# A change to a kernel

A Trainium2 kernel in Tile. Each change is traced through the code before it is run; then its result is given, and at the end why.

## The inputs

From the reference program:

~~~python
D_MODEL = 1024
BATCH = 1
SEQ = 512
DEPTH = 1
CHUNK = 64
MAX_STREAM_CHUNKS = 64
POOL_WINDOWS = (2, 4, 8, 16)
POOL_GROUPS = len(POOL_WINDOWS)
D_POOL = D_MODEL // 2
POOL_GW = D_POOL // POOL_GROUPS
D_CONV = D_MODEL // 2
CONV_WIDTH = 31
N_HEADS = 8
QK_NOPE = 64
QK_ROPE = 32
V_HEAD = 64
Q_LORA = 384
KV_LORA = 256
ROPE_THETA = 10000.0
Q_BLOCK = 128
N_BRANCH = 3
OFF_CONV = D_POOL
OFF_Q = OFF_CONV + 2 * D_CONV
OFF_KV = OFF_Q + Q_LORA
OFF_KR = OFF_KV + KV_LORA
OFF_GATE = OFF_KR + QK_ROPE
D_IN = OFF_GATE + N_BRANCH * D_MODEL
IN_SPLITS = (OFF_CONV, OFF_Q, OFF_KV, OFF_KR, OFF_GATE)
N_EXPERTS = 16
N_GROUPS = 4
EXPERTS_PER_GROUP = N_EXPERTS // N_GROUPS
TOPK_GROUPS = 1
TOP_K = 2
D_EXPERT = 512
MOE_BLOCK = 128
D_PLE = 256
DEEPNORM_ALPHA = (2 * DEPTH) ** 0.25
DEEPNORM_BETA = (8 * DEPTH) ** -0.25
LN_EPS = 1e-5
RMS_EPS = 1e-6
kernel_name = 'hybrid_pool_conv_mla_moe_deepnorm'
~~~

The reference program's inputs, by name, type and shape:

~~~text
x: float32 [1, 512, 1024]
p: float32 [1, 1, 512, 256]
positions: int32 [1, 512]
ln_in_g: float32 [1024]
ln_in_b: float32 [1024]
w_in: float32 [1, 1024, 5280]
b_gate: float32 [1, 3, 1024]
pool_w: float32 [1, 4, 128, 128]
pool_scale: float32 [1, 512]
pool_proj: float32 [1, 512, 1024]
conv_dw: float32 [1, 31, 512]
conv_b: float32 [1, 512]
conv_ln_g: float32 [1, 512]
conv_ln_b: float32 [1, 512]
conv_proj: float32 [1, 512, 1024]
q_norm_g: float32 [1, 384]
w_uq: float32 [1, 384, 768]
kv_norm_g: float32 [1, 256]
w_ukv: float32 [1, 256, 1024]
mla_proj: float32 [1, 512, 1024]
w_out: float32 [1, 1024, 1024]
ln1_g: float32 [1, 1024]
ln1_b: float32 [1, 1024]
w_router: float32 [1024, 16]
router_bias: float32 [16]
exp_w_up: float32 [1, 16, 1024, 1024]
exp_w_down: float32 [1, 16, 512, 1024]
ple_proj: float32 [1, 256, 1024]
ple_gate: float32 [1, 1024, 1024]
ln2_g: float32 [1, 1024]
ln2_b: float32 [1, 1024]
~~~

## The kernel

This version passes the check below. Parts that the changes do not touch are left out, as marked.

~~~python
import itertools
import math
from collections import deque
from contextlib import ExitStack
import concourse.bass as bass
import concourse.tile as tile
from concourse import mybir
from concourse._compat import with_exitstack
from concourse.masks import make_identity
F32 = mybir.dt.float32
F32R = mybir.dt.float32r
BF = mybir.dt.bfloat16
I32 = mybir.dt.int32
AF = mybir.ActivationFunctionType
OP = mybir.AluOpType
AX = mybir.AxisListType
PSUM = bass.MemoryType.PSUM
DRAM = bass.MemoryType.DRAM
P = 128
T = 512
D = 1024
KD = D // P
NT = T // P
NH = 8
E = 16
F = 512
CW = 31
ALPHA = 2.0 ** 0.25
LN_EPS = 1e-5
RMS_EPS = 1e-6
OFF_CONV = 512
OFF_Q = 1536
OFF_GATE = 2208
D_IN = 5280
PLO = (0, 240, 502, 764, 1024)
SCALE = 96 ** -0.5
NEG = -1e30
NU = 13
NV = 10
NR = 8
NS = 6
# ... lines 42 to 44 left out
LA = 3
LE = 15
GB_AT = 11
PLE_AT = (4, 9)
def sl(i, n=P):
    return slice(i * n, (i + 1) * n)
@with_exitstack
def trunk_kernel(ctx: ExitStack, tc: tile.TileContext, a, out, dbg=None):
    nc = tc.nc
    dbg = dbg or {}
    def pool(stack, name, side="left", **kw):
        return stack.enter_context(tc.tile_pool(name=name, bufs=1, side=side, reuse_waits="tile", **kw))
    const = pool(ctx, "const")
    small = pool(ctx, "small")
    ring = pool(ctx, "ring")
    psum = pool(ctx, "psum", space=PSUM)
    dram = pool(ctx, "dram", space=DRAM)
    mix, mrg, late, late2 = ExitStack(), ExitStack(), ExitStack(), ExitStack()
    pers = pool(ctx, "pers")
    gen = pool(mix, "gen")
    right = pool(mrg, "right", side="right")
    h_d = dram.tile([T, D], F32, name="h_d")
    h1_d = dram.tile([T, D], F32, name="h1_d")
    mg_d = dram.tile([D, T], F32, name="mg_d")
    th_d = dram.tile([D, T], F32, name="th_d")
    acc_d = dram.tile([T + P, D], F32, name="acc_d")
    def unit(name, shape, dt=F32R):
        return gen.tile([P] + list(shape), dt, name=name, tag="u", bufs=NU)
    def punit(name, shape, dt=F32R):
        return pers.tile([P] + list(shape), dt, name=name, tag="v", bufs=NV)
    def runit(name, shape, dt=F32R):
        return right.tile([P] + list(shape), dt, name=name, tag="r", bufs=NR)
    def wide(name, n=T, dt=F32):
        return gen.tile([P, n], dt, name=name, tag="s", bufs=NS)
    def keep2k(name, n=T, dt=F32):
        return gen.tile([P, n], dt, name=name, tag="zc", bufs=6)
    def tiny(name, n, bufs=3, dt=F32):
        return small.tile([P, n], dt, name=name, bufs=bufs)
    def acc(name):
        return psum.tile([P, 512], F32, name=name, tag="acc", bufs=4)
    def trp(name, dt=F32):
        return psum.tile([P, 512], dt, name=name, tag="tr", bufs=2)
    def rows(v, i0, n):
        return bass.AP(tensor=v.tensor, offset=v.offset + i0 * P, ap=[[P, n], [1, P]])
    def bcast(v, off, n):
        return bass.AP(tensor=v.tensor, offset=v.offset + off, ap=[[0, P], [1, n]])
    def tok(v, tt, n, w):
        return bass.AP(tensor=v.tensor, offset=v.offset + tt * P * w, ap=[[w, P], [1, n]])
    def wsrc(v, off, ld, nk, ncol):
        return bass.AP(tensor=v.tensor, offset=v.offset + off, ap=[[ld, P], [P * ld, nk], [1, ncol]])
    def split(raw, hi, lo, scale=None):
        if scale is None:
            nc.scalar.activation(hi, raw, AF.Copy)
            nc.vector.tensor_tensor(out=lo, in0=raw, in1=hi.bitcast(F32), op=OP.subtract)
        else:
            nc.scalar.activation(hi, raw, AF.Copy, scale=scale)
            nc.vector.scalar_tensor_tensor(out=lo, in0=raw, scalar=scale, in1=hi.bitcast(F32),
                                           op0=OP.mult, op1=OP.subtract)
    def mm3(o, lhs, rhs, first, last):
        nc.tensor.matmul(o, lhs[0], rhs[0], start=first, stop=False)
        nc.tensor.matmul(o, lhs[0], rhs[1], start=False, stop=False)
        nc.tensor.matmul(o, lhs[1], rhs[0], start=False, stop=last)
    ALL = slice(None)
    def pair(hl, *idx):
        return hl[0][idx], hl[1][idx]
    chunks = []
    ready = {}
    def want(key, name, off, ld, nk, ncol, alloc=None, gains=None):
        chunks.append((key, name, off, ld, nk, ncol, alloc, gains))
# ... lines 114 to 116 left out
    def raw_tile(key, shape):
        return gen.tile([P] + shape, F32, name="raw", tag="raw", bufs=3)
    def next_hl(nk, ncol):
        return [ring.tile([P, nk, ncol], F32R, name=n, tag=n, bufs=3) for n in ("whi", "wlo")]
    def emit_raw(i=None, alloc=None):
        i = len(raws) if i is None else i
        key, name, off, ld, nk, ncol = chunks[i][:6]
        pad = E if key[:2] == ("pg", 0) else 0
        raw = (alloc or raw_tile)(i, [nk, pad + ncol])
        if pad:
            nc.sync.dma_start(raw[:, :, :E], wsrc(a["w_router"], key[2] * 4 * P * E, E, nk, E))
        nc.sync.dma_start(raw[:, :, pad:], wsrc(a[name], off, ld, nk, ncol))
        raws[i] = raw
# ... lines 130 to 144 left out
    def take(key, ahead=2):
        i = next(i for i, c in enumerate(chunks) if c[0] == key)
        while emitted[0] < min(i + 1 + ahead, half_chunks):
            emit_chunk()
        while len(raws) < min(i + 4, half_chunks):
            emit_raw()
        return ready.pop(key)
    def junk(n):
        return gen.tile([P, D], BF, name="jk", tag="fa", bufs=1)[:, :n]
    def layer_stats(x, n):
        s1 = tiny("s1", 1)
        jk = junk(n)
        nc.scalar.activation(jk, x, AF.Copy, accum_out=s1)
# ... lines 158 to 160 left out
        jk = junk(n)
        nc.scalar.activation(jk, x, AF.Square, bias=nm, accum_out=s2)
# ... lines 163 to 167 left out
    def layer_norm(x, g, b, parts=1):
        nm, rs = layer_stats(x, D)
        w = D // parts
        nc.vector.scalar_tensor_tensor(out=x[:, :w], in0=x[:, :w], scalar=nm, in1=g[:, :w], op0=OP.add, op1=OP.mult)
        for i in range(parts):
            c = sl(i, w)
            if i:
                nc.vector.scalar_tensor_tensor(out=x[:, c], in0=x[:, c], scalar=nm, in1=g[:, c],
                                               op0=OP.add, op1=OP.mult)
            nc.vector.scalar_tensor_tensor(out=x[:, c], in0=x[:, c], scalar=rs, in1=b[:, c],
                                           op0=OP.mult, op1=OP.add)
    def load_gb(g, b, alloc):
        r = []
        for n, v in (("lng", g), ("lnb", b)):
            t = alloc(n, [D], F32)
            nc.sync.dma_start(t, bcast(v, 0, D))
            r.append(t)
        return r
    def dump(name, tt, src):
        if name in dbg:
            nc.gpsimd.dma_start(dbg[name][sl(tt), :], src)
    xt = []
    def load_x(tt):
        x = punit("xt", [D], F32)
        nc.sync.dma_start(x, tok(a["x"], tt, D, D))
        xt.append(x)
    load_x(0)
    gb_in = load_gb(a["ln_in_g"], a["ln_in_b"], punit)
    for tt in range(1, NT):
        load_x(tt)
    ident = const.tile([P, P], F32, name="ident")
    make_identity(nc, ident)
    mhalf = const.tile([P, 8], F32, name="mhalf")
    nc.vector.memset(mhalf, -0.5)
    warm = small.tile([P, 1], F32, name="warm", bufs=1)
# ... lines 203 to 214 left out
    def want_qkv(hf):
        want(("uq", hf, 0), "w_uq", 384 * hf, 768, 2, 384, gains=[("q_norm_g", 0), ("q_norm_g", 1)])
        want(("uq", hf, 1), "w_uq", 384 * hf + 2 * P * 768, 768, 1, 384, gains=[("q_norm_g", 2)])
        want(("ukv", hf), "w_ukv", 512 * hf, D, 2, 512, gains=[("kv_norm_g", 0), ("kv_norm_g", 1)])
    def want_gates(br, proj):
        for m in range(KD):
            want(("gl", br, m), "w_in", OFF_GATE + br * D + P * m, D_IN, KD, P)
            if proj and m % 2 == 0:
                want(("pj", br, m // 2), proj, P * m, D, 4, 256)
# ... lines 224 to 235 left out
    def want_ple(q):
        n = PLO[q + 1] - PLO[q]
        for j in range(2):
            want(("pg", q, j), "ple_gate", PLO[q] + 4 * j * P * D, D, 4, n)
        want(("pp", q), "ple_proj", PLO[q], D, 2, n)
    def want_expert(part, e, n):
        nk = 4 if part == "xu" else 2
        for q in range(nk):
            want((part, e, n, q), {"xu": "exp_w_up", "xd": "exp_w_down"}[part],
                 e * 2 * nk * P * D + 2 * q * P * D + 512 * n, D, 2, 512)
    def want_down(e):
        for n in range(2):
            want_expert("xd", e, n)
# ... lines 249 to 261 left out
    def new_T(name, alloc):
        return [[alloc(f"{name}{s}{q}", [2, T]) for q in range(KD // 2)] for s in range(2)]
    def kT_of(hl, k, cols):
        return hl[0][k // 2][:, k % 2, cols], hl[1][k // 2][:, k % 2, cols]
    def transpose_split(src, tt, hl):
        for q in range(4):
            pp = trp("tp")
            for k in range(2):
                nc.tensor.transpose(pp[:, sl(k)], src[:, sl(2 * q + k)], ident)
            split(pp[:, :256].rearrange("p (k c) -> p k c", k=2), hl[0][q][:, :, sl(tt)], hl[1][q][:, :, sl(tt)])
    hT = new_T("hT", unit)
    for tt in range(NT):
# ... lines 274 to 277 left out
    def w_in_tile(o, w, cols=ALL):
        for k in range(KD):
            mm3(o[:, cols], pair(w, ALL, k, ALL), kT_of(hT, k, cols), k == 0, k == KD - 1)
# ... lines 281 to 289 left out
    vr = gen.tile([64, P], F32, name="vr", tag="s", bufs=NS)
# ... lines 291 to 298 left out
    dwr = gen.tile([32, 512], F32, name="dwr", tag="s", bufs=NS)
    nc.sync.dma_start(dwr[:CW, :], bass.AP(tensor=a["conv_dw"].tensor, offset=a["conv_dw"].offset,
                                              ap=[[512, CW], [1, 512]]))
    pos_i = gen.tile([P, NT], I32, name="pos_i", bufs=1)
    nc.sync.dma_start(pos_i, bass.AP(tensor=a["positions"].tensor, offset=a["positions"].offset,
                                       ap=[[1, P], [P, NT]]))
    vec = gen.tile([P, nvec], F32, name="vec", bufs=1)
# ... lines 306 to 308 left out
    vhalf = gen.tile([P, nvec], F32, name="vhalf", bufs=1)
    nc.vector.tensor_scalar(vhalf, vec, 0.5, None, op0=OP.mult)
    dw = gen.tile([P, 4, 32], F32, name="dw", bufs=1)
# ... lines 312 to 316 left out
    def vcol(name, i, half=False):
        c = vo[name] + i
        return (vhalf if half else vec)[:, c:c + 1]
    def conv_tile(key):
        if key in first:
            return first[key][0]
        ps = acc("c1")
        w_in_tile(ps, take(key))
        return ps
# ... lines 326 to 328 left out
        th = wide("th")
        nc.scalar.activation(th, pg, AF.Tanh, scale=0.5)
# ... lines 331 to 346 left out
    def tap(n):
        for _ in range(n):
            next(tap_it, None)
    def conv_norm():
        nrm = []
        for tt in range(NT):
# ... lines 353 to 374 left out
    def zero_acc(zr):
        nc.gpsimd.memset(zr, 0.0)
        for i in range(NT + 1):
            nc.gpsimd.dma_start(acc_d[sl(i), :].rearrange("p (n c) -> p n c", n=2),
                                zr[:, None, :].to_broadcast([P, 2, 512]))
    zero_acc(wide("zr"))
    posf = gen.tile([P, NT], F32, name="posf", bufs=1)
    nc.vector.tensor_copy(posf, pos_i)
    invf = gen.tile([P, 16], F32, name="invf", bufs=1)
    for j in range(16):
        nc.gpsimd.memset(invf[:, j:j + 1], float(10000.0 ** (-j / 16.0)))
    ang = gen.tile([P, NT, 16], F32, name="ang", bufs=1)
    for tt in range(NT):
        nc.vector.tensor_scalar(ang[:, tt, :], invf, posf[:, tt:tt + 1], None, op0=OP.mult)
    cs = gen.tile([P, 2, NT, 16], F32, name="cs", bufs=1)
# ... lines 390 to 393 left out
    for s, (turn, lag) in enumerate(((0.25, 0.5 * math.pi), (0.0, 0.0))):
        kk = gen.tile([P, NT, 16], F32, name="kk", bufs=2)
        nc.vector.tensor_scalar(kk, ang, 1.0 / (2.0 * math.pi), turn, op0=OP.mult, op1=OP.add)
        nc.vector.tensor_scalar(kk, kk, magic, magic, op0=OP.add, op1=OP.subtract)
        rr = gen.tile([P, NT, 16], F32, name="rr", bufs=2)
# ... lines 399 to 405 left out
    cos2 = gen.tile([P, NT, 2, 16], F32, name="cos2", bufs=1)
    sin2 = gen.tile([P, NT, 2, 16], F32, name="sin2", bufs=1)
# ... lines 408 to 411 left out
    def rope(o, x, tt, n):
        c = cos2[:, tt:tt + 1]
        s = sin2[:, tt:tt + 1]
        if n > 1:
            c = c.to_broadcast([P, n, 2, 16])
            s = s.to_broadcast([P, n, 2, 16])
        ta = gen.tile([P, n, 2, 16], F32, name="ropea", tag=f"ropea{n}", bufs=2)
        tb = gen.tile([P, n, 2, 16], F32, name="ropeb", tag=f"ropeb{n}", bufs=2)
        nc.vector.tensor_tensor(out=ta, in0=x, in1=c, op=OP.mult)
        nc.vector.tensor_tensor(out=tb, in0=x, in1=s, op=OP.mult)
        nc.vector.tensor_tensor(out=o[:, :, 0, :], in0=ta[:, :, 0, :], in1=tb[:, :, 1, :], op=OP.add)
        nc.vector.tensor_tensor(out=o[:, :, 1, :], in0=ta[:, :, 1, :], in1=tb[:, :, 0, :], op=OP.add)
    rcnt = gen.tile([P, 16], F32, name="rcnt", bufs=1)
# ... lines 425 to 430 left out
    krot = gen.tile([P, NT, 1, 2, 16], F32, name="krot", bufs=1)
# ... lines 432 to 452 left out
    def latents_T(tt, latq, latk):
        for k in range(5):
            pp = trp("tl")
            src = latq[:, sl(k)] if k < 3 else latk[:, sl(k - 3)]
            nc.tensor.transpose(pp[:, :P], src, ident)
            split(pp[:, :P], cT[k][:, 0, sl(tt)], cT[k][:, 1, sl(tt)])
    for tt in range(NT):
# ... lines 460 to 482 left out
    def pool_map(g):
        ps = acc("pg")
        mm3(ps, pair(pw, ALL, g, ALL), (mh[0][g // 2][:, g % 2, :], mh[1][g // 2][:, g % 2, :]), True, True)
        split(ps, pm[0][g // 2][:, g % 2, :], pm[1][g // 2][:, g % 2, :], vcol("pool_scale", g))
# ... lines 487 to 517 left out
        def heads_T(tt, qa, ka):
            for src, dst in ((qa, qT), (ka, kT)):
                for j in range(2):
                    pp = trp("tqk")
                    for h in range(2):
                        nc.tensor.transpose(pp[:96, sl(h)], src[:, 2 * j + h, :], ident)
                    split(pp[:96, :256].rearrange("p (h c) -> p h c", h=2), dst[j][0][:96, :, sl(tt)],
                          dst[j][1][:96, :, sl(tt)])
        for tt in range(NT):
# ... lines 527 to 530 left out
    def attend(t, h, qp):
# ... lines 532 to 536 left out
        if j == 0 and qp == 0:
            fas[h // 2] = gen.tile([P, T], F32, name="fa", tag="fa", bufs=1)
        fa = fas[h // 2]
        nk = 2 * qp + 2
        ph = [[gen.tile([P, 2, 256], F32R, name=f"pT{s}", tag="pt", bufs=5) for s in range(2)] for _ in range(qp + 1)]
        for s in range(2):
            nc.gpsimd.memset(ph[qp][s][:, 1, 0:P].bitcast(F32), 0.0)
        for qb in (2 * qp, 2 * qp + 1):
            n = P * (qb + 1)
            nn = max(n, 256)
            ps = psum.tile([P, 512], F32, name="sc", tag="sc", bufs=2)
# ... lines 548 to 567 left out
        po = psum.tile([P, 512], F32, name="po", tag="sc", bufs=2)
# ... lines 569 to 581 left out
    def gate(br, m):
        ps = acc("gl")
        w_in_tile(ps, take(("gl", br, m)))
        th = wide("th")
        nc.scalar.activation(th, ps, AF.Tanh, scale=0.5, bias=vcol("b_gate", br * KD + m, True))
        return th
    wp = {}
    def project(br, m, src, th, part):
        if m % 2 == 0:
            wp[br] = take(("pj", br, m // 2))
        py = acc("y")
        for k in range(4):
            mm3(py, pair(wp[br], ALL, k, sl(m % 2)), (src(0, k), src(1, k)), k == 0, k == 3)
        nc.vector.scalar_tensor_tensor(out=th, in0=th, scalar=1.0, in1=py, op0=OP.add, op1=OP.mult)
        if part:
            pt_ = wide("part")
            nc.gpsimd.dma_start(pt_, mg_d[sl(m), :])
            nc.vector.tensor_tensor(out=th, in0=th, in1=pt_, op=OP.add)
    t0 = qkv(0)
    pw = take(("pw",), 0)
    for g in range(4):
        pool_map(g)
    for m in range(KD):
        th = gate(0, m)
        project(0, m, lambda s, k: pm[s][k // 2][:, k % 2, :], th, False)
# ... lines 607 to 609 left out
    t1 = qkv(1)
    for m in range(KD):
        th = gate(1, m)
        nc.gpsimd.dma_start(th_d[sl(m), :], th)
        attend(t1, 4 + m // 2, m % 2)
        tap(5)
    for m in range(KD):
        th = gate(2, m)
        project(2, m, lambda s, k: att[k // 2][s][:, k % 2, :], th, True)
# ... lines 619 to 622 left out
    mT = new_T("mT", runit)
    for m in range(KD):
        th = wide("thc")
        nc.gpsimd.dma_start(th, th_d[sl(m), :])
        project(1, m, lambda s, k: cvh[s][k // 2][:, k % 2, :], th, True)
        hi, lo = kT_of(mT, m, ALL)
        nc.scalar.activation(hi, th, AF.Copy, scale=0.5)
# ... lines 630 to 634 left out
    resid = pool(ctx, "resid")
    moe = pool(ctx, "moe")
    lateA = pool(late, "lateA")
    def lunit(name, shape, dt=F32R):
        return lateA.tile([P] + list(shape), dt, name=name, bufs=1)
    def wide(name, n=T, dt=F32):
        return moe.tile([P, n], dt, name=name, tag="s", bufs=3)
    def junk(n):
        return moe.tile([P, D], BF, name="jk", tag="s", bufs=3)[:, :n]
    def rt(n, *s, dt=F32):
        return moe.tile([P] + list(s), dt, name=n, bufs=1)
    raw_slots = deque([[pers, "v", NV, -1] for _ in range(NV)] + [[moe, "mr2", NR2, -1] for _ in range(NR2)])
    hl_slots = deque([(ring, ("whi", "wlo"), 3)] * 3 + [(moe, ("xhi", "xlo"), NP2)] * NP2)
    held = {"gb": True, "pg": True}
    late_raws = {next(i for i, c in enumerate(chunks) if c[0] == ("xu", 0, 0, q)): t
                 for q, t in enumerate(("xe0", "xe1", "ae", "yb"))}
    def raw_free():
        i = raw_slots[0][3]
        return not held[i] if i in held else i < emitted[0]
    def raw_tile(owner, shape, dt=F32):
        slot = raw_slots[0]
        raw_slots.rotate(-1)
        slot[3] = owner
        return slot[0].tile([P] + shape, dt, name="raw", tag=slot[1], bufs=slot[2])
    def next_hl(nk, ncol):
        pl, tags, n = hl_slots[0]
        hl_slots.rotate(-1)
        return [pl.tile([P, nk, ncol], F32R, name=t, tag=t, bufs=n) for t in tags]
    def prefetch():
        while raw_free():
            i = next((i for i in range(emitted[0], len(chunks)) if i not in raws and i not in late_raws), None)
            if i is None:
                return
            emit_raw(i)
    def take(key, ahead=0):
        i = next(i for i, c in enumerate(chunks) if c[0] == key)
        advance(min(i + 1 + ahead, len(chunks)) - emitted[0])
        return ready.pop(key)
    def advance(n):
        for _ in range(n):
            emit_chunk()
            prefetch()
    def gather(si, xg):
        nc.gpsimd.indirect_dma_start(out=xg, out_offset=None, in_=h1_d[:, :],
                                     in_offset=bass.IndirectOffsetOnAxis(ap=si, axis=0),
                                     bounds_check=T - 1, oob_is_err=False)
        return xg
    first = emitted[0]
    while len(raws) < first + GB_AT:
        emit_raw()
    h1 = []
    for tt in range(NT):
        h1.append(resid.tile([P, D], F32, name=f"h1{tt}", bufs=1))
        nc.gpsimd.dma_start(h1[tt], h_d[sl(tt), :])
    gb1 = load_gb(a["ln1_g"], a["ln1_b"], lambda n, s_, dt: raw_tile("gb", s_))
    pg_hl = [raw_tile("pg", [4, PLO[1] + E], F32R) for _ in range(2)]
    pt = [wide(f"pt{j}").rearrange("p (t c) -> p t c", t=2) for j in range(2)]
    for j in range(2):
        nc.sync.dma_start(pt[j], bass.AP(tensor=a["p"].tensor, offset=a["p"].offset + j * 2 * P * 256,
                                         ap=[[256, P], [P * 256, 2], [1, 256]]))
    rbias = rt("rbias", E)
# ... lines 696 to 714 left out
    def w_out_tiles(n, q, tt, w):
        for k in range(2):
            mm3(ps[n, tt], kT_of(mT, 2 * q + k, sl(tt)), pair(w, ALL, k, ALL), q == 0 and k == 0, q == 3 and k == 1)
    s1 = rt("s1h", NT, 2)
    def w_out_done(n, tt):
        hr = h1[tt][:, sl(n, 512)]
        nc.vector.scalar_tensor_tensor(out=hr, in0=hr, scalar=ALPHA, in1=ps[n, tt], op0=OP.mult, op1=OP.add,
                                       accum_out=s1[:, tt, n:n + 1])
    for tt in range(NT):
        ps[0, tt] = acc("wo")
    for q in range(4):
        w = take(("wo", 0, q), LA)
        for tt in range(NT):
            w_out_tiles(0, q, tt, w)
        if q == 1:
            for k in range(2):
                pp = trp("pp")
                for tt in range(NT):
                    nc.tensor.transpose(pp[:, sl(tt)], pt[tt // 2][:, tt % 2, sl(k)], ident)
                nc.scalar.activation(pT[0][:, k, :], pp, AF.Copy, scale=0.5)
                nc.vector.scalar_tensor_tensor(out=pT[1][:, k, :], in0=pp, scalar=0.5, in1=pT[0][:, k, :].bitcast(F32),
                                               op0=OP.mult, op1=OP.subtract)
    for tt in range(NT):
# ... lines 738 to 740 left out
    def norm_sums(tt):
        w_out_done(1, tt)
        nm = tiny("nm", 1)
        nc.vector.tensor_scalar(nm, s1[:, tt, 0:1], s1[:, tt, 1:2], -1.0 / D, op0=OP.add, op1=OP.mult)
        return nm
    def norm_scale(tt, nm):
        s2 = tiny("s2", 1)
        nc.scalar.activation(junk(D), h1[tt], AF.Square, bias=nm, accum_out=s2)
        nc.vector.scalar_tensor_tensor(out=h1[tt], in0=h1[tt], scalar=nm, in1=gb1[0], op0=OP.add, op1=OP.mult)
        ve = tiny("ve", 1)
        nc.vector.tensor_scalar(ve, s2, 1.0 / D, LN_EPS, op0=OP.mult, op1=OP.add)
        rs = tiny("rs", 1)
        nc.gpsimd.tensor_tensor(out=rs, in0=ve, in1=mhalf[:, :1], op=OP.pow)
        return rs
    def norm_shift(tt, rs):
        nc.vector.scalar_tensor_tensor(out=h1[tt], in0=h1[tt], scalar=rs, in1=gb1[1], op0=OP.mult, op1=OP.add)
        nc.gpsimd.dma_start(h1_d[sl(tt), :], h1[tt])
        dump("h1", tt, h1[tt])
    def h1_T(tt):
        for q in range(2):
            pp = trp("tp")
            for k in range(4):
                nc.tensor.transpose(pp[:, sl(k)], h1[tt][:, sl(4 * q + k)], ident)
            split(pp.rearrange("p (k c) -> p k c", k=4), h1T[0][:, sl(q, 4), sl(tt)], h1T[1][:, sl(q, 4), sl(tt)])
    pw_ = {}
    pgs = {}
    def ple_gate(q, tt, k0=0, k1=KD):
        n = PLO[q + 1] - PLO[q] + (E if q == 0 else 0)
        if k0 == 0:
            pgs[q, tt] = acc("plg")[:, :n]
        for k in range(k0, k1):
            if ("pg", q, k // 4) not in pw_:
                pw_["pg", q, k // 4] = take(("pg", q, k // 4))
            mm3(pgs[q, tt], (h1T[0][:, k, sl(tt)], h1T[1][:, k, sl(tt)]), pair(pw_["pg", q, k // 4], ALL, k % 4, ALL),
                k == 0, k == KD - 1)
    def ple_mm(q, tt, k0=0):
        ple_gate(q, tt, k0)
        n = PLO[q + 1] - PLO[q]
        pg = pgs[q, tt]
        if q == 0:
            nc.scalar.activation(aff[:, tt, :], pg[:, :E], AF.Tanh, scale=0.5)
            pg = pg[:, E:]
        th = moe.tile([P, n], F32, name="eth", bufs=3)
        nc.scalar.activation(th, pg, AF.Tanh, scale=0.5)
        if ("pp", q) not in pw_:
            pw_["pp", q] = take(("pp", q))
        pe = psum.tile([P, 512], F32, name="pe", tag="sc", bufs=2)[:, :n]
        for k in range(2):
            mm3(pe, (pT[0][:, k, sl(tt)], pT[1][:, k, sl(tt)]), pair(pw_["pp", q], ALL, k, ALL), k == 0, k == 1)
        return q, tt, th, pe
    def ple_add(q, tt, th, pe):
        nc.vector.scalar_tensor_tensor(out=th, in0=th, scalar=1.0, in1=pe, op0=OP.add, op1=OP.mult)
        hr = h1[tt][:, PLO[q]:PLO[q + 1]]
        nc.vector.scalar_tensor_tensor(out=hr, in0=hr, scalar=ALPHA, in1=th, op0=OP.mult, op1=OP.add)
    def w_out_row(tt, qs):
        for q in qs:
            if q == 0:
                ps[1, tt] = psum.tile([P, 512], F32, name="wo", tag="sc", bufs=2)
            w_out_tiles(1, q, tt, w2[q])
    w_out_row(0, range(4))
    norm_shift(0, norm_scale(0, norm_sums(0)))
    w_out_row(1, range(4))
    sums = norm_sums(1)
    w_out_row(2, range(1))
    h1_T(0)
    norm_shift(1, norm_scale(1, sums))
    w_out_row(2, range(1, 4))
    w_out_row(3, range(1))
    sums = norm_sums(2)
    advance(1)
    h1_T(1)
    rs = norm_scale(2, sums)
    w_out_row(3, range(1, 4))
# ... lines 814 to 816 left out
    mrg.close()
    moer = pool(ctx, "moer", side="right")
    raw_slots.extendleft([[moer, "mr3", NR3, -1] for _ in range(NR3)])
    for i, t in late_raws.items():
        emit_raw(i, lambda i, shape: moer.tile([P] + shape, F32, name="raw", tag=t, bufs=1))
    advance(1)
    norm_shift(3, rs)
    held["gb"] = False
    prefetch()
    ple_gate(0, 0)
    h1_T(2)
    ple_gate(0, 1, 0, 4)
    e0 = ple_mm(0, 0, KD)
    h1_T(3)
    e1 = ple_mm(0, 1, 4)
    ple_add(*e0)
    advance(2)
    e2 = ple_mm(0, 2)
    ple_add(*e1)
    ple_gate(0, 3, 0, 4)
    held["pg"] = False
    advance(1)
    ple_add(*e2)
    e3 = ple_mm(0, 3, 4)
    nc.vector.tensor_scalar(aff, aff, 1.0, 0.5, op0=OP.add, op1=OP.mult)
    sel = rt("sel", NT, E)
    nc.vector.tensor_tensor(out=sel, in0=aff, in1=rbias[:, None, :].to_broadcast([P, NT, E]), op=OP.add)
    s4 = sel.rearrange("p t (g e) -> p (t g) e", e=4)
    pr6 = rt("pr6", NT * 4, 6)
    nc.vector.tensor_tensor(out=pr6[:, :, 0:3], in0=s4[:, :, 0:3], in1=s4[:, :, 1:4], op=OP.add)
# ... lines 847 to 850 left out
    def first_max(v, n, name, o=None):
        mx = rt(name + "m", NT)
        nc.vector.tensor_reduce(out=mx, in_=v, axis=AX.X, op=OP.max)
        if o is None:
            o = rt(name, NT, n)
        nc.vector.tensor_tensor(out=o, in0=v, in1=mx[:, :, None].to_broadcast([P, NT, n]), op=OP.is_equal)
        nc.vector.tensor_tensor(out=o, in0=o, in1=desc[:, None, :n].to_broadcast([P, NT, n]), op=OP.mult)
        nc.vector.tensor_reduce(out=mx, in_=o, axis=AX.X, op=OP.max)
        nc.vector.tensor_tensor(out=o, in0=desc[:, None, :n].to_broadcast([P, NT, n]),
                                in1=mx[:, :, None].to_broadcast([P, NT, n]), op=OP.is_equal)
        return o
    kept = first_max(gs, 4, "keep")
    selm = rt("selm", NT, E)
    sm4 = selm.rearrange("p t (g e) -> p (t g) e", e=4)
    def per_expert(v):
        return v.rearrange("p t g -> p (t g)")[:, :, None].to_broadcast([P, NT * 4, 4])
    nc.vector.tensor_tensor(out=sm4, in0=s4, in1=per_expert(kept), op=OP.mult)
    off = rt("off", NT, 4)
    nc.vector.tensor_scalar(off, kept, 1.0, 1e30, op0=OP.subtract, op1=OP.mult)
# ... lines 870 to 875 left out
    first_max(selm2, E, "oh1", oh[1])
    ohb = rt("ohb", NT, E, dt=BF)
    nc.vector.tensor_tensor(out=ohb, in0=oh[0], in1=oh[1], op=OP.add)
    f0 = ple_mm(1, 0)
    ple_gate(1, 1)
    pps = trp("pos")
    for tt in range(NT):
        o = pps[:, sl(tt, E)]
        for t2 in range(tt + 1):
            nc.tensor.matmul(o, tri if t2 == tt else ones, ohb[:, t2, :], start=t2 == 0, stop=t2 == tt)
    wts = rt("wts", NT, 2)
    wsum = rt("wsum", NT)
    pk_ = rt("pk", NT, 2)
    prod = [rt(f"prod{c}", NT, E) for c in range(2)]
    for c in range(2):
        nc.vector.tensor_tensor(out=prod[c], in0=aff, in1=oh[c], op=OP.mult)
    ple_add(*e3)
    for c in range(2):
        nc.vector.tensor_reduce(out=wts[:, :, c], in_=prod[c], axis=AX.X, op=OP.add)
    nc.vector.tensor_reduce(out=wsum, in_=wts, axis=AX.X, op=OP.add)
    for c in range(2):
        nc.vector.tensor_tensor(out=rv[c][:, :, 0, :], in0=oh[c], in1=tokid[:, :, None].to_broadcast([P, NT, E]),
                                op=OP.mult)
# ... lines 899 to 906 left out
    for c in range(2):
        nc.vector.tensor_tensor(out=rv[c][:, :, 1, :], in0=oh[c], in1=wts[:, :, c:c + 1].to_broadcast([P, NT, E]),
                                op=OP.mult)
        av = wide("av").rearrange("p (t s) -> p t s", t=NT)
        nc.vector.tensor_tensor(out=av, in0=slotf[:, None, :].to_broadcast([P, NT, P]),
                                in1=pk_[:, :, c:c + 1].to_broadcast([P, NT, P]), op=OP.is_equal)
        avs.append(av)
    f1 = ple_mm(1, 1, KD)
    ple_gate(1, 2, 0, 4)
    pslot = trp("slot")
    for c in range(2):
        for tt in range(NT):
            nc.tensor.matmul(pslot[:, :48], avs[c][:, tt, :], rv[c][:, tt].rearrange("p a e -> p (a e)"),
                             start=(c == 0 and tt == 0), stop=(c == 1 and tt == NT - 1))
    gidx = rt("gidx", E, dt=I32)
    nc.vector.tensor_scalar(gidx, pslot[:, :E], float(T), None, op0=OP.add)
    xg = moer.tile([P, D], F32, name="xg", bufs=1)
    nc.gpsimd.memset(xg, 0.0)
    gather(gidx[:, 0:1], xg)
    ple_add(*f0)
    f2 = ple_mm(1, 2, 4)
    ple_add(*f1)
    advance(2)
    sv = rt("sv", 3, E)
    nc.vector.tensor_copy(sv.rearrange("p a e -> p (a e)"), pslot[:, :48])
    sif = rt("sif", E)
    nc.vector.tensor_scalar(sif, sv[:, 2, :], -1.0, 1.0, op0=OP.mult, op1=OP.add)
    nc.vector.scalar_tensor_tensor(out=sif, in0=sif, scalar=trash, in1=sv[:, 0, :], op0=OP.mult, op1=OP.add)
    sidx = rt("sidx", E, dt=I32)
    nc.vector.tensor_scalar(sidx, sif, float(T), None, op0=OP.add)
    ple_add(*f2)
    ple_gate(1, 3, 0, 4)
    def flip(xg):
        xe = [moer.tile([P, KD, P], F32R, name=f"xe{s}", tag=f"xe{s}", bufs=1) for s in range(2)]
        for q in range(2):
            pp = trp("tx")
            for k in range(4):
                nc.tensor.transpose(pp[:, sl(k)], xg[:, sl(4 * q + k)], ident)
            split(pp.rearrange("p (k c) -> p k c", k=4), xe[0][:, sl(q, 4), :], xe[1][:, sl(q, 4), :])
        return xe
    def up_proj(xe, w_up, up, count):
        for _ in range(count):
            k, n, w = next(w_up)
            mm3(up[n], pair(xe, ALL, k, ALL), w, k == 0, k == KD - 1)
    def glu(up):
        s = wide("s")
        nc.scalar.activation(s, up[0], AF.Silu)
        nc.vector.tensor_tensor(out=s, in0=s, in1=up[1], op=OP.mult)
        return s
    def act_T(s, pl=None):
        pp = trp("ta")
        for k in range(4):
            nc.tensor.transpose(pp[:, sl(k)], s[:, sl(k)], ident)
        ae = (pl or moer).tile([P, 2, 4, P], F32R, name="ae", tag="ae", bufs=1)
        ae = [ae[:, s_] for s_ in range(2)]
        split(pp.rearrange("p (k c) -> p k c", k=4), ae[0], ae[1])
        return ae
    def down_proj(ae, w_dn):
        dn = [psum.tile([P, 512], F32, name="dn", tag="sc", bufs=2) for _ in range(2)]
        for k, n, w in w_dn:
            mm3(dn[n], pair(ae, ALL, k, ALL), w, k == 0, k == 3)
        return dn
    def scatter(dn, wt, si, pl=None):
        yb = (pl or moer).tile([P, D], F32, name="yb", tag="yb", bufs=1)
        for n in range(2):
            nc.scalar.activation(yb[:, sl(n, 512)], dn[n], AF.Copy, scale=wt)
        nc.gpsimd.indirect_dma_start(out=acc_d[:, :], out_offset=bass.IndirectOffsetOnAxis(ap=si, axis=0),
                                     in_=yb, in_offset=None, compute_op=OP.add)
    def stream(key, n, first, last, ahead=None):
        for q in range(first, last):
            w = take(key + (n, q), ahead)
            for k in range(2):
                yield 2 * q + k, n, pair(w, ALL, k, ALL)
    def row_stream(v, base, nk):
        for k in range(nk):
            raw = raw_tile(None, [2, 512])
            ix = small.tile([P, 1], I32, name="ix", bufs=4)
            nc.vector.tensor_scalar(ix, base, float(k * P), None, op0=OP.add)
            nc.gpsimd.indirect_dma_start(out=raw.rearrange("p n c -> p (n c)"), out_offset=None,
                                         in_=v.rearrange("l e k n -> (l e k) n"),
                                         in_offset=bass.IndirectOffsetOnAxis(ap=ix, axis=0))
            hl = next_hl(2, 512)
            split(raw, hl[0], hl[1])
            for n in range(2):
                yield k, n, pair(hl, ALL, n, ALL)
    def extra_block(i, cum, cume, eid, lane):
        def st(n, *s, dt=F32):
            return moe.tile([P] + list(s), dt, name=n, tag="x" + n, bufs=1)
# ... lines 995 to 1006 left out
        nc.vector.tensor_scalar(shift, er[:, 1:2], float(P), None, op0=OP.mult)
        pslot = trp("slot")
        for c in range(2):
            for tt in range(NT):
# ... lines 1011 to 1017 left out
                nc.vector.tensor_tensor(out=sp, in0=pk_[:, tt, c:c + 1], in1=shift, op=OP.subtract)
                av = wide("av")[:, :P]
                nc.vector.tensor_scalar(av, slotf, sp, None, op0=OP.is_equal)
                nc.tensor.matmul(pslot[:, :3], av, rv, start=(c == 0 and tt == 0), stop=(c == 1 and tt == NT - 1))
        sx = st("sx", 3)
        nc.vector.tensor_copy(sx, pslot[:, :3])
        sf = st("sf", 1)
        nc.vector.tensor_scalar(sf, sx[:, 2:3], -1.0, 1.0, op0=OP.mult, op1=OP.add)
        nc.vector.scalar_tensor_tensor(out=sf, in0=sf, scalar=trash, in1=sx[:, 0:1], op0=OP.mult, op1=OP.add)
        si = st("si", 1, dt=I32)
        nc.vector.tensor_scalar(si, sf, float(T), None, op0=OP.add)
        bu = st("bu", 1)
        nc.vector.tensor_scalar(bu, er[:, 0:1], float(D), lane, op0=OP.mult, op1=OP.add)
        bd = st("bd", 1)
        nc.vector.tensor_scalar(bd, er[:, 0:1], float(F), lane, op0=OP.mult, op1=OP.add)
        up = [acc("up") for _ in range(2)]
        xg = raw_tile(None, [D])
        nc.gpsimd.memset(xg, 0.0)
        up_proj(flip(gather(si, xg)), row_stream(a["exp_w_up"], bu, KD), up, 2 * KD)
        scatter(down_proj(act_T(glu(up)), row_stream(a["exp_w_down"], bd, 4)), sx[:, 1:2], si)
    def overflow():
        n_extra = nc.values_load(novi[0:1, 0:1], min_val=0, max_val=7)
        with tc.If(n_extra > 0):
            eid = rt("eid", E)
            nc.gpsimd.iota(eid, pattern=[[1, E]], base=0, channel_multiplier=0, allow_small_or_imprecise_dtypes=True)
            lane = rt("lane", 1)
            nc.gpsimd.iota(lane, pattern=[[0, 1]], base=0, channel_multiplier=1, allow_small_or_imprecise_dtypes=True)
            cume = rt("cume", E)
            nc.vector.tensor_copy(cume[:, 0:1], over[:, 0:1])
            for j in range(1, E):
                nc.vector.tensor_tensor(out=cume[:, j:j + 1], in0=cume[:, j - 1:j], in1=over[:, j:j + 1], op=OP.add)
            cum = rt("cum", E)
            nc.vector.tensor_tensor(out=cum, in0=cume, in1=over, op=OP.subtract)
            for i in range(7):
                extra_block(i, cum, cume, eid, lane)
    def final_loads():
        for tt in range(NT):
            nc.gpsimd.dma_start(h1[tt], acc_d[sl(tt), :], accum_op=OP.add)
    def up_part(e, n):
        if n == 0:
            ups[e] = [acc("up") for _ in range(2)]
        up_proj(xe, stream(("xu", e), n, 0, 4, LA if e < LE else 1), ups[e], KD)
    def down(ae, e, between=None):
        dn = [psum.tile([P, 512], F32, name="dn", tag="sc", bufs=2) for _ in range(2)]
        for n in range(2):
            for k, n, w in stream(("xd", e), n, 0, 2, LA if e < LE - 1 else 1):
                mm3(dn[n], pair(ae, ALL, k, ALL), w, k == 0, k == 3)
            if between and n == 0:
                between()
        if e + 1 < E:
            scatter(dn, sv[:, 1, e:e + 1], sidx[:, e:e + 1], lateB if e + 2 == E else None)
        return dn
    ups = {}
    xe = flip(xg)
    gather(gidx[:, 1:2], xg)
    ple_add(*ple_mm(1, 3, 4))
    up_part(0, 0)
    pcn = trp("cnt")
    for tt in range(NT):
        nc.tensor.matmul(pcn[:, :E], ones, ohb[:, tt, :], start=tt == 0, stop=tt == NT - 1)
    over = rt("over", E)
    nc.vector.tensor_scalar(over, pcn[:, :E], 128.0, None, op0=OP.is_gt)
# ... lines 1080 to 1082 left out
    nc.vector.tensor_reduce(out=nov, in_=over, axis=AX.X, op=OP.add)
    novi = rt("novi", 1, dt=I32)
    nc.vector.tensor_copy(novi, nov)
    up_part(0, 1)
    for e in range(E):
        s = glu(ups[e])
        if e + 1 < E:
            xe = flip(xg)
        if e + 2 < E:
            gather(gidx[:, e + 2:e + 3], xg)
        if 0 < e < E - 1:
            down(ae, e - 1)
        elif e == E - 1:
            last_ae = []
            down(ae, e - 1, lambda: last_ae.extend(act_T(s, lateB)))
        if e in PLE_AT:
            for tt in range(NT):
                ple_add(*ple_mm(2 + PLE_AT.index(e), tt))
                if tt == 0:
                    advance(2)
        if 0 < e < E - 1:
            ae = act_T(s)
        if e + 1 < E:
            up_part(e + 1, 0)
            if e == 0:
                ae = act_T(s)
            up_part(e + 1, 1)
        if e == PLE_AT[1]:
            late.close()
            lateB = pool(ctx, "lateB")
            toks = wide("toks")
            nc.gpsimd.iota(toks, pattern=[[1, T]], base=-T, channel_multiplier=0,
                           allow_small_or_imprecise_dtypes=True)
            last_hit = lateB.tile([P, T], F32R, name="last_hit", bufs=1)
            nc.vector.tensor_scalar(last_hit, toks, sv[:, 0, E - 1:E], None, op0=OP.is_equal)
    dn = down(last_ae, E - 1)
    gb2 = load_gb(a["ln2_g"], a["ln2_b"], lambda n, s_, dt: lateB.tile([P] + s_, dt, name=n, bufs=1))
    manual.close()
    wl = sv[:, 1, E - 1:E]
    yl = [lateB.tile([P, 2, 512], F32R, name=f"yl{s_}", bufs=1) for s_ in range(2)]
# ... lines 1123 to 1128 left out
    def final_psum(tt, n):
        if tt < 2:
            return acc("fin")
        if tt == 2:
            return trp("fin")
        return psum.tile([P, 512], F32, name="fin", tag="sc", bufs=2)
    def final_sum(tt):
        po = [final_psum(tt, n) for n in range(2)]
        s1 = tiny("s1h", 2)
        for n in range(2):
            for s_ in range(2):
                nc.tensor.matmul(po[n], last_hit[:, sl(tt)], yl[s_][:, n, :], start=s_ == 0, stop=tt == 0 and s_ == 1)
            if tt == 0:
                hr = h1[tt][:, sl(n, 512)]
                nc.vector.scalar_tensor_tensor(out=hr, in0=po[n], scalar=1.0, in1=hr, op0=OP.mult, op1=OP.add,
                                               accum_out=s1[:, n:n + 1])
                po[n] = hr
            else:
                nc.tensor.matmul(po[n], ident, h1[tt][:, sl(n, 512)], start=False, stop=True)
                nc.scalar.activation(junk(T), po[n], AF.Copy, accum_out=s1[:, n:n + 1])
        nm = tiny("nm", 1)
# ... lines 1150 to 1154 left out
    def final_scale(tt):
        po, nm, s2 = fst[tt]
        r = h1[tt]
        for n in range(2):
            nc.vector.scalar_tensor_tensor(out=r[:, sl(n, 512)], in0=po[n], scalar=nm, in1=gb2[0][:, sl(n, 512)],
                                           op0=OP.add, op1=OP.mult)
        ve = tiny("ve", 1)
        nc.vector.tensor_scalar(ve, s2[:, 0:1], s2[:, 1:2], 1.0 / D, op0=OP.add, op1=OP.mult)
        nc.vector.tensor_scalar(ve, ve, LN_EPS, None, op0=OP.add)
        rs = tiny("rs", 1)
        nc.gpsimd.tensor_tensor(out=rs, in0=ve, in1=mhalf[:, :1], op=OP.pow)
        return rs
    def final_store(tt, rs):
        for n in range(2):
            hr = h1[tt][:, sl(n, 512)]
            nc.vector.scalar_tensor_tensor(out=hr, in0=hr, scalar=rs, in1=gb2[1][:, sl(n, 512)],
                                           op0=OP.mult, op1=OP.add)
            nc.sync.dma_start(out[sl(tt), sl(n, 512)], hr)
    fst = [final_sum(0), final_sum(1)]
    frs = [final_scale(0)]
    for tt in range(1, NT):
# ... lines 1176 to 1180 left out
_INS = ['x', 'p', 'positions', 'ln_in_g', 'ln_in_b', 'w_in', 'b_gate', 'pool_w', 'pool_scale', 'pool_proj',
# ... lines 1182 to 1184 left out
def kernel(**inputs):
# ... lines 1186 to 1190 left out
    for name in _INS:
        v = np.ascontiguousarray(inputs[name])
        arrays[f"in_{name}_dram"] = v
        aps[name] = nc.dram_tensor(f"in_{name}_dram", v.shape, mybir.dt.from_np(v.dtype), kind="ExternalInput").ap()
    out = nc.dram_tensor("out_0_dram", (1, T, D), F32, kind="ExternalOutput").ap()
# ... lines 1196 to 1200 left out
~~~

## The check

Each version is built for the chip and then run in the instruction-level simulator with its race detector on. The run must end, and the outputs must be finite and agree with the reference within bounds. A version can fail by a data race, a semaphore race, a deadlock, NaN or inf, wrong values, a read of memory that it has not written, or a refusal by the build. The simulator fills memory that was never written with NaN and refuses most reads of bytes that still belong to an earlier tile. Tile gives a tile its slot at its first write; tiles of one tag take their slots in the order in which the code first writes them, while other ready work may be reordered; a deadlock over slots is found when the kernel is built.

## Change 1, to the kernel above

~~~diff
--- before.py
+++ after.py
@@ -638,9 +638,9 @@
     def lunit(name, shape, dt=F32R):
         return lateA.tile([P] + list(shape), dt, name=name, bufs=1)
     def wide(name, n=T, dt=F32):
-        return moe.tile([P, n], dt, name=name, tag="s", bufs=3)
+        return moe.tile([P, n], dt, name=name, tag="s", bufs=4)
     def junk(n):
-        return moe.tile([P, D], BF, name="jk", tag="s", bufs=3)[:, :n]
+        return moe.tile([P, D], BF, name="jk", tag="s", bufs=4)[:, :n]
     def rt(n, *s, dt=F32):
         return moe.tile([P] + list(s), dt, name=n, bufs=1)
     raw_slots = deque([[pers, "v", NV, -1] for _ in range(NV)] + [[moe, "mr2", NR2, -1] for _ in range(NR2)])
@@ -756,9 +756,9 @@
         nc.vector.scalar_tensor_tensor(out=h1[tt], in0=h1[tt], scalar=rs, in1=gb1[1], op0=OP.mult, op1=OP.add)
         nc.gpsimd.dma_start(h1_d[sl(tt), :], h1[tt])
         dump("h1", tt, h1[tt])
-    def h1_T(tt):
+    def h1_T(tt, bank=trp):
         for q in range(2):
-            pp = trp("tp")
+            pp = bank("tp")
             for k in range(4):
                 nc.tensor.transpose(pp[:, sl(k)], h1[tt][:, sl(4 * q + k)], ident)
             split(pp.rearrange("p (k c) -> p k c", k=4), h1T[0][:, sl(q, 4), sl(tt)], h1T[1][:, sl(q, 4), sl(tt)])
@@ -773,25 +773,33 @@
                 pw_["pg", q, k // 4] = take(("pg", q, k // 4))
             mm3(pgs[q, tt], (h1T[0][:, k, sl(tt)], h1T[1][:, k, sl(tt)]), pair(pw_["pg", q, k // 4], ALL, k % 4, ALL),
                 k == 0, k == KD - 1)
-    def ple_mm(q, tt, k0=0):
-        ple_gate(q, tt, k0)
-        n = PLO[q + 1] - PLO[q]
+    def ple_act(q, tt, th):
         pg = pgs[q, tt]
         if q == 0:
             nc.scalar.activation(aff[:, tt, :], pg[:, :E], AF.Tanh, scale=0.5)
             pg = pg[:, E:]
-        th = moe.tile([P, n], F32, name="eth", bufs=3)
         nc.scalar.activation(th, pg, AF.Tanh, scale=0.5)
+    def ple_proj(q, tt, pe):
         if ("pp", q) not in pw_:
             pw_["pp", q] = take(("pp", q))
-        pe = psum.tile([P, 512], F32, name="pe", tag="sc", bufs=2)[:, :n]
         for k in range(2):
             mm3(pe, (pT[0][:, k, sl(tt)], pT[1][:, k, sl(tt)]), pair(pw_["pp", q], ALL, k, ALL), k == 0, k == 1)
-        return q, tt, th, pe
-    def ple_add(q, tt, th, pe):
+    def ple_mm(q, tt, k0=0, bank=None):
+        ple_gate(q, tt, k0)
+        n = PLO[q + 1] - PLO[q]
+        th = moe.tile([P, n], F32, name="eth", bufs=3)
+        ple_act(q, tt, th)
+        pe = acc("pe") if q == 1 and tt < 2 else psum.tile([P, 512], F32, name="pe", tag="sc", bufs=2)
+        ple_proj(q, tt, pe[:, :n])
+        return q, tt, th, pe[:, :n]
+    def ple_mul(th, pe):
         nc.vector.scalar_tensor_tensor(out=th, in0=th, scalar=1.0, in1=pe, op0=OP.add, op1=OP.mult)
+    def ple_sum(q, tt, th):
         hr = h1[tt][:, PLO[q]:PLO[q + 1]]
         nc.vector.scalar_tensor_tensor(out=hr, in0=hr, scalar=ALPHA, in1=th, op0=OP.mult, op1=OP.add)
+    def ple_add(q, tt, th, pe):
+        ple_mul(th, pe)
+        ple_sum(q, tt, th)
     def w_out_row(tt, qs):
         for q in qs:
             if q == 0:
@@ -823,21 +831,20 @@
     norm_shift(3, rs)
     held["gb"] = False
     prefetch()
+    th0 = [wide("th0").rearrange("p (t c) -> p t c", t=2)[:, :, :PLO[1]] for _ in range(2)]
     ple_gate(0, 0)
-    h1_T(2)
+    ple_act(0, 0, th0[0][:, 0])
+    h1_T(2, acc)
     ple_gate(0, 1, 0, 4)
-    e0 = ple_mm(0, 0, KD)
     h1_T(3)
-    e1 = ple_mm(0, 1, 4)
-    ple_add(*e0)
+    ple_gate(0, 1, 4)
+    ple_act(0, 1, th0[0][:, 1])
     advance(2)
-    e2 = ple_mm(0, 2)
-    ple_add(*e1)
-    ple_gate(0, 3, 0, 4)
+    ple_gate(0, 2)
+    ple_act(0, 2, th0[1][:, 0])
+    ple_gate(0, 3)
+    ple_act(0, 3, th0[1][:, 1])
     held["pg"] = False
-    advance(1)
-    ple_add(*e2)
-    e3 = ple_mm(0, 3, 4)
     nc.vector.tensor_scalar(aff, aff, 1.0, 0.5, op0=OP.add, op1=OP.mult)
     sel = rt("sel", NT, E)
     nc.vector.tensor_tensor(out=sel, in0=aff, in1=rbias[:, None, :].to_broadcast([P, NT, E]), op=OP.add)
@@ -860,6 +867,13 @@
                                 in1=mx[:, :, None].to_broadcast([P, NT, n]), op=OP.is_equal)
         return o
     kept = first_max(gs, 4, "keep")
+    advance(1)
+    pe0 = []
+    for j in range(2):
+        pe = psum.tile([P, 512], F32, name="pe0", tag="sc", bufs=2)
+        pe0.append(pe.rearrange("p (t c) -> p t c", t=2)[:, :, :256][:, :, :PLO[1]])
+        for t2 in range(2):
+            ple_proj(0, 2 * j + t2, pe0[j][:, t2])
     selm = rt("selm", NT, E)
     sm4 = selm.rearrange("p t (g e) -> p (t g) e", e=4)
     def per_expert(v):
@@ -889,7 +903,6 @@
     prod = [rt(f"prod{c}", NT, E) for c in range(2)]
     for c in range(2):
         nc.vector.tensor_tensor(out=prod[c], in0=aff, in1=oh[c], op=OP.mult)
-    ple_add(*e3)
     for c in range(2):
         nc.vector.tensor_reduce(out=wts[:, :, c], in_=prod[c], axis=AX.X, op=OP.add)
     nc.vector.tensor_reduce(out=wsum, in_=wts, axis=AX.X, op=OP.add)
@@ -911,6 +924,8 @@
         nc.vector.tensor_tensor(out=av, in0=slotf[:, None, :].to_broadcast([P, NT, P]),
                                 in1=pk_[:, :, c:c + 1].to_broadcast([P, NT, P]), op=OP.is_equal)
         avs.append(av)
+    for j in range(2):
+        ple_mul(th0[j], pe0[j])
     f1 = ple_mm(1, 1, KD)
     ple_gate(1, 2, 0, 4)
     pslot = trp("slot")
@@ -926,7 +941,9 @@
     ple_add(*f0)
     f2 = ple_mm(1, 2, 4)
     ple_add(*f1)
-    advance(2)
+    advance(1)
+    for tt in range(NT):
+        ple_sum(0, tt, th0[tt // 2][:, tt % 2])
     sv = rt("sv", 3, E)
     nc.vector.tensor_copy(sv.rearrange("p a e -> p (a e)"), pslot[:, :48])
     sif = rt("sif", E)
@@ -936,14 +953,11 @@
     nc.vector.tensor_scalar(sidx, sif, float(T), None, op0=OP.add)
     ple_add(*f2)
     ple_gate(1, 3, 0, 4)
-    def flip(xg):
-        xe = [moer.tile([P, KD, P], F32R, name=f"xe{s}", tag=f"xe{s}", bufs=1) for s in range(2)]
-        for q in range(2):
-            pp = trp("tx")
-            for k in range(4):
-                nc.tensor.transpose(pp[:, sl(k)], xg[:, sl(4 * q + k)], ident)
-            split(pp.rearrange("p (k c) -> p k c", k=4), xe[0][:, sl(q, 4), :], xe[1][:, sl(q, 4), :])
-        return xe
+    def flip(xg, q):
+        pp = trp("tx")
+        for k in range(4):
+            nc.tensor.transpose(pp[:, sl(k)], xg[:, sl(4 * q + k)], ident)
+        split(pp.rearrange("p (k c) -> p k c", k=4), xe[0][:, sl(q, 4), :], xe[1][:, sl(q, 4), :])
     def up_proj(xe, w_up, up, count):
         for _ in range(count):
             k, n, w = next(w_up)
@@ -1033,7 +1047,10 @@
         up = [acc("up") for _ in range(2)]
         xg = raw_tile(None, [D])
         nc.gpsimd.memset(xg, 0.0)
-        up_proj(flip(gather(si, xg)), row_stream(a["exp_w_up"], bu, KD), up, 2 * KD)
+        gather(si, xg)
+        for q in range(2):
+            flip(xg, q)
+        up_proj(xe, row_stream(a["exp_w_up"], bu, KD), up, 2 * KD)
         scatter(down_proj(act_T(glu(up)), row_stream(a["exp_w_down"], bd, 4)), sx[:, 1:2], si)
     def overflow():
         n_extra = nc.values_load(novi[0:1, 0:1], min_val=0, max_val=7)
@@ -1056,7 +1073,12 @@
     def up_part(e, n):
         if n == 0:
             ups[e] = [acc("up") for _ in range(2)]
-        up_proj(xe, stream(("xu", e), n, 0, 4, LA if e < LE else 1), ups[e], KD)
+        for q in range(2):
+            up_proj(xe, stream(("xu", e), n, 2 * q, 2 * q + 2, LA if e < LE else 1), ups[e], 4)
+            if n == 1 and e + 1 < E:
+                flip(xg, q)
+        if n == 1 and e + 2 < E:
+            gather(gidx[:, e + 2:e + 3], xg)
     def down(ae, e, between=None):
         dn = [psum.tile([P, 512], F32, name="dn", tag="sc", bufs=2) for _ in range(2)]
         for n in range(2):
@@ -1068,7 +1090,9 @@
             scatter(dn, sv[:, 1, e:e + 1], sidx[:, e:e + 1], lateB if e + 2 == E else None)
         return dn
     ups = {}
-    xe = flip(xg)
+    xe = [moer.tile([P, KD, P], F32R, name=f"xe{s_}", tag=f"xe{s_}", bufs=1) for s_ in range(2)]
+    for q in range(2):
+        flip(xg, q)
     gather(gidx[:, 1:2], xg)
     ple_add(*ple_mm(1, 3, 4))
     up_part(0, 0)
@@ -1086,10 +1110,6 @@
     up_part(0, 1)
     for e in range(E):
         s = glu(ups[e])
-        if e + 1 < E:
-            xe = flip(xg)
-        if e + 2 < E:
-            gather(gidx[:, e + 2:e + 3], xg)
         if 0 < e < E - 1:
             down(ae, e - 1)
         elif e == E - 1:
@@ -1099,7 +1119,7 @@
             for tt in range(NT):
                 ple_add(*ple_mm(2 + PLE_AT.index(e), tt))
                 if tt == 0:
-                    advance(2)
+                    advance(1)
         if 0 < e < E - 1:
             ae = act_T(s)
         if e + 1 < E:
~~~

### Trace

1. The hunks in order.
- `wide` and `junk`: moe tag "s" goes from 3 to 4 slots, 2048 more bytes per partition.
- `h1_T` takes a bank function.
- `ple_mm` is split into `ple_act`, `ple_proj`, `ple_mul` and `ple_sum`. For q == 1 and tt < 2 the projection uses tag "acc" instead of "sc".
- Quarter 0: two `th0` tiles in tag "s". All four gates come first; the projections go into two `pe0` banks after `kept`.
- `ple_add(*e3)` goes. `ple_mul` is placed after the `avs` loop and `ple_sum` after f1.
- `advance(2)` becomes `advance(1)` before `sv`.
- `flip(xg, q)` writes half of one lasting `xe`, also in `extra_block`.
- `up_part` interleaves the flips for expert e+1 and then the gather for e+2. The loop loses both.
- `advance(2)` becomes `advance(1)` at `PLE_AT`.

2. Shapes of `th0` and `pe0`. A `wide` tile of 512 splits into [P, 2, 256], cut to 240 = PLO[1]. The gate tile has 240 + 16 columns and `pg[:, E:]` has 240, which fits `th0[0][:, 0]`. `pe0[j]` is [P, 2, 240] in one 2 KiB bank, and `ple_mul` combines equal shapes with one PSUM input on the Vector engine. All columns read are written by `ple_act` and `ple_proj`.

3. Does the second start in a `pe0` bank damage the first half? `ple_proj(0, 2j)` issues six matmuls with start at k == 0 and stop at the end; `ple_proj(0, 2j+1)` then starts in columns 256 to 495. The Trainium skill's PSUM page says that a start clears the bank's written-bits and not its data, and that matmuls complete in program order. The first group is finished by then, so its sums stay.

4. Slots of "acc" (4). In first-write order: plg(0,0), tp, tp, plg(0,1), plg(0,2), plg(0,3). The fifth needs plg(0,0), already read by `ple_act(0, 0, ...)`. The sixth needs the first tp, already read by its split. Then plg(1,0), pe(1,0), plg(1,1), pe(1,1), plg(1,2) and plg(1,3) follow. The slot for plg(1,2) was plg(1,0), read in f0. For plg(1,3), the slots of plg(1,1), read in f1, and of pe(1,0), read by `ple_add(*f0)`, are both freed by reads earlier in the code. The two `up` tiles take slots whose tiles were read before `ple_gate(1, 3, 0, 4)`. No slot of "acc" waits on later work.

5. Slots of "sc" (2) and "s" (4). `pe0` holds both "sc" banks until the two `ple_mul`; f0 and f1 use "acc" meanwhile, and f2 asks for "sc" after them. In "s" the two `th0` and the two `av` make four. The next printed user is `glu`, after the four `ple_sum`. `eth` keeps 3 slots for f0, f1, f2, and (1,3) reuses the one freed by `ple_add(*f0)`. Lines 899 to 906 are left out, so a further "s" user there cannot be checked. The growth of 2 KiB cannot be summed, since NR2 and the rest are not printed.

6. `ple_sum` order. `h1` columns 0 to 239 are scaled once per tt, after the transposes of `h1_T`, and f0 and f1 touch 240 to 501. The products are those of the old `ple_add`.

7. `up_part` by hand. For e = 0, n = 1, q = 0: `stream(..., 0, 2)` yields k = 0..3, four matmuls, then `flip(xg, 0)` overwrites `xe[:, 0:4]`. The n = 0 pass has already read those columns, and the remaining reads are k = 4..7. After q = 1 the second half is replaced and `gather(gidx[:, 2:3], xg)` follows both transposes. At e = 7 the flip takes expert 8 and the gather fetches 9. At e = 14 the flip takes 15 with no gather; at e = 15 there is neither. Data and indices match the old loop, and Tile orders the overwrite behind the reads.

8. `extra_block` with the shared `xe`. The name is the enclosing function's, bound before the loop. The call of `overflow` is not among the printed lines. After the last `up_part` the tile is dead, so nothing printed is harmed.

9. Who owns the slots of tags "xe0" and "xe1" before the first flip? `late_raws` maps the chunks ("xu", 0, 0, 0..3) to tags "xe0", "xe1", "ae", "yb", and `emit_raw(i, lambda i, shape: moer.tile([P] + shape, F32, name="raw", tag=t, bufs=1))` loads raw weights there. Each has one slot. So `xe[0]` can be first written only after chunk (xu,0,0,0) has been split, and `xe[1]` only after (xu,0,0,1). How many chunks have been emitted when the flip comes?

10. The count, with the chunk order of `want_ple` (pg q 0, pg q 1, pp q) and experts behind quarter 1 (the calls are left out). Suppose that pg00 and pg01 are emitted when `ple_gate(0, 0)` has run. Old code: e0 takes pp0, `advance(2)` gives pg10 and pg11, `advance(1)` gives pp1, and the last `advance(2)` gives xu000 and xu001. Both slots are free in code order before `xe = flip(xg)`. That pair fits the two tags exactly.

11. New code: `advance(2)` gives pp0 and pg10, `advance(1)` gives pg11, f0's `take(("pp", q))` gives pp1, and the last `advance(1)` gives only xu000. If pp0 was already out before, the sequence is pg10, pg11, pp1, xu000: the same end. Only an earlier lead of two chunks would bring xu001 in.

12. What happens at the flip then? `split(..., xe[0][...], xe[1][...])` has the Vector engine write `xe[1]`. That tile's slot still belongs to the raw of (xu,0,0,1). The only reader of that raw is its split, emitted by `take` in `up_part(0, 0)` with LA = 3, after the flips in the code. That split also uses the Vector engine for its low half. In code order, the flip's subtract waits for a release that sits behind it on the same engine.

13. Can reordering save it? The split of xu001 does not depend on the flip, so a free scheduler could move it ahead, provided that its hl slot is free: pp0 or pg10 precede it and their readers come before. However, `manual.close()` stands after `down(last_ae, E - 1)`, so some mode named manual covers the code before it. Its opening is in a left-out line. If it keeps code order, the wait has no end and the build finds it.

14. Tags "ae" and "yb" for comparison. Chunks xu002 and xu003 are emitted by the first `take` of `up_part(0, 0)`, before `act_T` and `scatter`. Those still keep code order; only "xe1" loses it.

15. The `PLE_AT` cut. `advance(1)` there only delays emission; later takes catch up with LA. `held["pg"] = False` comes after the last gate of quarter 0, with no more chunks emitted before it than in the old code. No raw runs short there.

16. Weighing. Data flow, banks and shapes of the new order hold. The fault met first is the slot of "xe1": the flip needs the release of a raw whose split now follows it. It is certain under code order, and would be escaped by free reordering or by an unseen lead of chunks. The forecast is a deadlock over that slot, found at the build, with real doubt because those lines are left out.

Verdict before the run: it deadlocks (chance of passing: 39 in 100).

### Result

The version deadlocked.

~~~text
DeadlockException: Deadlock detected!
Tile raw_5260 (needed by I-5261, InstDMACopy from kernel.py::128) is waiting for a slot of tag 'v' of pool 'pers' (bufs=10); all of that tag's slots are held by raw_4415, raw_4421, raw_4451, raw_4495, raw_4525, raw_4559, raw_4563, raw_4695, raw_4952, raw_4954.
Tile xe1_5195 (needed by I-5202, InstTensorTensor from kernel.py::98) is waiting for a slot of tag 'xe1' (without tag= or offset=, a tile's tag is its name) of pool 'moer' (bufs=1); all of that tag's slots are held by raw_4756.
Tile whi_5256 (needed by I-5258, InstActivation from kernel.py::97) is waiting for a slot of tag 'whi' (without tag= or offset=, a tile's tag is its name) of pool 'ring' (bufs=3); all of that tag's slots are held by whi_5164, whi_5238, whi_5246.
If the tiles on a line above must be live at the same time, raise bufs= for their tag or give some of them another tag.
  line 1216, in kernel: with tile.TileContext(nc) as tc:
~~~

## Trying a fix

Steps 9 to 12 found it: `xe1_5195`, written by the flip's subtract I-5202, waits for `raw_4756`, the raw of ("xu", 0, 0, 1). The `advance(1)` before the four `ple_sum` leaves its split behind. One more chunk must be emitted there.

~~~diff
--- before.py
+++ after.py
@@ -942,5 +942,5 @@
     f2 = ple_mm(1, 2, 4)
     ple_add(*f1)
-    advance(1)
+    advance(2)
     for tt in range(NT):
         ple_sum(0, tt, th0[tt // 2][:, tt % 2])
~~~

The added emission puts the split of ("xu", 0, 0, 1) ahead of both first flips, so "xe1" is released in code order. The chunk order and the high and low slots then match the passing kernel at this point. The waits for "v" and "whi" likely follow from the stalled flip. Risks are a further user of tag "s" in lines 899 to 906, the 2 KiB of growth, and a lead counted wrongly through left-out lines. Chance of passing: 84 in 100.

The patched version passed the check.

The pass confirms that emitting one more chunk before the first flip cures the fault on "xe1"; the patched version was not run on a chip. It also bears out the forecast that the "v" and "whi" waits were consequences. The patch gives up only the change's later emission of that chunk. The `advance(1)` at `PLE_AT` needed no mending, though no run tested that hunk alone. The try rested on left-out lines for further users of tag "s", for the space and for the lead of chunks.

## Why change 1 failed

The rule comes from the section on the check: a tile gets its slot at its first write, so a borrowed one-slot tag must have been released by work that does not itself wait behind that write. Before the change, the last `advance(2)` protected these lines: it put the splits of both raws that borrow "xe0" and "xe1" ahead of the first flip in the code.

On a chip. The build stops while the instructions are being ordered, so no program exists and nothing reaches a chip.

The trace in hindsight. The forecast was right. Steps 9 to 12 decided it. One count is false: step 7 says "yields k = 0..3, four matmuls"; those are four `mm3` calls, so 12 matmuls. Step 1 is also wrong on one point: `ple_mm` is split into `ple_act` and `ple_proj` only, while `ple_mul` and `ple_sum` come from `ple_add`. Step 10 rested on a supposed chunk order, since the calls are left out, and step 13 on the unseen meaning of `manual`. The first result shows that no earlier lead of chunks brought xu001 in and that no reordering escaped the wait. The pass of the patched version shows that one further chunk was enough, and that neither the fourth slot of "s" nor its 2 KiB, left open in step 5, made the check fail.

To carry over. When a change drops or moves `advance` calls in a kernel whose prefetched raws borrow one-slot tags, count the chunks emitted before the first write of each borrowing tile, and check that the split of the raw holding that slot does not wait behind that write; a place earlier in the code serves, provided that the split's hl slot is freed by work that does not itself wait behind the split.
